# A change to a kernel

A Trainium2 kernel in raw Bass. Each change is traced through the code before it is run; then its result is given, and at the end why.

## The inputs

From the reference program:

~~~python
D_MODEL = 1024
BATCH = 1
SEQ = 2048
DEPTH = 1
HEAD_DIM = 64
N_HEADS_A = 8
N_KV_A = 2
N_HEADS_B = 8
D_A = N_HEADS_A * HEAD_DIM
D_KV_A = N_KV_A * HEAD_DIM
D_B = N_HEADS_B * HEAD_DIM
D_MIX = D_A + D_B
D_IN = D_A + 2 * D_KV_A + 3 * D_B
D_FF = 4 * D_MODEL
D_PLE = 256
GRID_W = 64
ROPE_THETA = 10000.0
ROPE_HALF = HEAD_DIM // 2
Q_BLOCK = 128
DILATED_PATTERNS = ((128, 1), (512, 4), (2048, 16))
N_BUCKETS = 32
MAX_DISTANCE = 1024
EPS = 1e-6
NEG_BIG = -1e30
kernel_name = "hymba_axial_gqa_dilated_swa_encoder_layer"
_drawn_inputs = setup_inputs
def setup_inputs(seed: int = 0) -> dict:
    key = jax.random.key(seed)
    ks = jax.random.split(key, 20)
    nrm = lambda k, shape, scale: jax.random.normal(k, shape, jnp.float32) * scale
    gain = lambda k, shape: 1.0 + 0.05 * jax.random.normal(k, shape, jnp.float32)
    return {
        "x": nrm(ks[0], (BATCH, SEQ, D_MODEL), 1.0),
        "p": nrm(ks[1], (DEPTH, BATCH, SEQ, D_PLE), 1.0),
        "w_in": nrm(ks[2], (DEPTH, D_MODEL, D_IN), D_MODEL ** -0.5),
        "g_attn_pre": gain(ks[3], (DEPTH, D_MODEL)),
        "g_q": gain(ks[4], (DEPTH, HEAD_DIM)),
        "g_k": gain(ks[5], (DEPTH, HEAD_DIM)),
        "g_out_a": gain(ks[6], (DEPTH, D_A)),
        "g_out_b": gain(ks[7], (DEPTH, D_B)),
        "w_out": nrm(ks[8], (DEPTH, D_MIX, D_MODEL), D_MIX ** -0.5),
        "g_attn_post": gain(ks[9], (DEPTH, D_MODEL)),
        "rel_bias": nrm(ks[10], (N_BUCKETS, N_HEADS_B), 0.5),
        "g_mlp_pre": gain(ks[11], (DEPTH, D_MODEL)),
        "w_ff1": nrm(ks[12], (DEPTH, D_MODEL, D_FF), D_MODEL ** -0.5),
        "w_ff2": nrm(ks[13], (DEPTH, D_FF, D_MODEL), D_FF ** -0.5),
        "g_mlp_post": gain(ks[14], (DEPTH, D_MODEL)),
        "g_ple": gain(ks[15], (DEPTH, D_MODEL)),
        "w_ple_gate": nrm(ks[16], (DEPTH, D_MODEL, D_MODEL), D_MODEL ** -0.5),
        "w_ple_proj": nrm(ks[17], (DEPTH, D_PLE, D_MODEL), D_PLE ** -0.5),
    }
def setup_inputs(seed=0):
    import zlib
    import numpy as np
    out = dict(_drawn_inputs(seed))
    spreads = {}
    factors = {'g_ple': 23.875}
    for name, (base, spread) in spreads.items():
        noise = np.random.default_rng([zlib.crc32(name.encode()), seed]).standard_normal(out[name].shape)
        drawn = base * np.exp(spread * noise) if base else spread * noise
        out[name] = __import__('jax').numpy.asarray(drawn.astype(out[name].dtype))
    for name, factor in factors.items():
        out[name] = (out[name] * factor).astype(out[name].dtype)
    return out
~~~

## The kernel

This version passes the check below. Parts that the changes do not touch are left out, as marked.

~~~python
import math
from contextlib import ExitStack
import numpy as np
import concourse.bass as bass
from concourse import mybir
from concourse.alu_op_type import AluOpType as ALU
F32 = mybir.dt.float32
F32R = mybir.dt.float32r
ACT = mybir.ActivationFunctionType
AXX = mybir.AxisListType.X
P = 128
D = 1024
# ... lines 13 to 16 left out
D_FF = 4096
KD = D // P
BT = 512
TT = BT // P
# ... lines 21 to 26 left out
BANK = 512
CH = 2048
NBIAS = 33
NRAW, NSPL = 3, 2
# ... lines 31 to 35 left out
PAIRS = ((0, 0), (0, 1), (1, 0))
# ... lines 37 to 88 left out
class FeedInputs:
    CW = 1024
# ... lines 91 to 100 left out
    def load_consts(self, sp, gates, gains):
        for i, g in enumerate(gates):
            sp.dma_start(self.gate_in[:, i, :], g).then_inc(self.const_in, 16)
        for i, g in enumerate(gains):
            sp.dma_start(self.g_row[:, i, :], row_broadcast(g)).then_inc(self.const_in, 16)
    def load_w(self, sp, chunks):
        for C, chunk in enumerate(chunks):
# ... lines 108 to 114 left out
def project_phase(nc, x, w_in, g_pre, g_q, g_k, rope, ident_d, rel_bias, onehot, scr, step, ident):
# ... lines 116 to 127 left out
    with ExitStack() as ctx:
# ... lines 129 to 144 left out
        w_sp = [k.sb(f"w_split{h}", [P, NSPL, CH], F32R) for h in range(2)]
# ... lines 146 to 157 left out
        acc, tp, bias_bank = bank[0:4], bank[4:6], bank[6:8]
# ... lines 159 to 164 left out
        tp_done, hi_done, lo_done = (k.sem(n) for n in ("tp_done", "hi_done", "lo_done"))
        w_in_dma = k.sems("w_dma", NRAW)
        w_hi, w_lo, w_used = k.sem("w_hi"), k.sem("w_lo"), k.sem("w_used")
        acc_done, evicted = k.sem("acc_done"), k.sem("evicted")
# ... lines 169 to 178 left out
        def _(sp):
# ... lines 180 to 232 left out
            for n, s in enumerate(w_in_dma):
# ... lines 234 to 236 left out
        def _(pool):
            pool.memset(zrow[:], 0.0).then_inc(pad_out, 1)
            pool.sem_inc(w_lo, NRAW)
            pool.sem_inc(w_used, 1)
# ... lines 241 to 249 left out
            with pool.Fori(0, NBLK // 2) as it:
                for c in range(2 * NCH):
# ... lines 252 to 256 left out
                    else:
                        pool.wait_ge(w_used, it * 8 + 4 * pu + [0, 3, 5, 7].index(prev) + 2)
                    pool.sem_inc(step, 1)
                    pool.tensor_scalar(w_sp[0][:, half, :], w_raw[:, slot, :], 1.0, 0.0, ALU.mult, ALU.add
                                       ).then_inc(w_hi, 1)
                    pool.wait_ge(w_hi, it * (2 * NCH) + c + 1)
                    pool.tensor_tensor(w_sp[1][:, half, :], w_raw[:, slot, :], w_sp[0][:, half, :].bitcast(F32),
                                       ALU.subtract).then_inc(w_lo, 1)
        @block.tensor
        def _(pe):
            def turn(nb, t):
                pe.wait_ge(xn_done, nb * TT + t + 1)
                for half in range(2):
                    if not (isinstance(nb, int) and t == 0):
                        pe.wait_ge(lo_done, (nb * TT + t) * 2 + half - 1)
                    for j in range(4):
                        kk = 4 * half + j
                        mm = pe.transpose(tp[half][:, j * P:(j + 1) * P], xn[:, t % 2, kk * P:(kk + 1) * P], ident[:])
                    mm.then_inc(tp_done, 1)
# ... lines 276 to 279 left out
            with pe.Fori(0, NBLK // 2) as it:
                for u in range(2):
                    b = it * 2 + u
                    for i in range(NCH):
# ... lines 284 to 290 left out
                        w = [h[:, c % NSPL, :].rearrange("p (k n) -> p k n", k=n_k) for h in w_sp]
                        for t in range(TT):
                            if i == 0:
                                pe.wait_ge(lo_done, b * (2 * TT) + 2 * t + 2)
                            if first:
                                pe.wait_ge(evicted, b * (NG * TT) + TT * g + t + 1)
                            for kk in range(n_k):
                                for q, (a, m) in enumerate(PAIRS):
                                    mm = pe.matmul(acc[t][:, 0:width], xT[u][a][:, k0 + kk, t * P:(t + 1) * P],
                                                   w[m][:, kk, :], start=first and kk == 0 and q == 0,
                                                   stop=last and kk == n_k - 1 and q == 2)
                            if last:
                                mm.then_inc(acc_done, 1)
                        if not last:
                            mm.then_inc(w_used, 1)
# ... lines 306 to 315 left out
        def _(act):
# ... lines 317 to 331 left out
            with act.Fori(0, NBLK // 2) as it:
                for u in range(2):
                    b = it * 2 + u
                    for i in range(NCH):
# ... lines 336 to 344 left out
                        if i == NCH - 1 or GROUP_OF[i + 1] != g:
                            for t in range(TT):
                                act.wait_ge(acc_done, b * (NG * TT) + TT * g + t + 1)
                                if g <= 1:
                                    n = (NHA, NKV)[g] * HD
                                    act.wait_ge(qs_free, b * (2 * TT) + TT * g + t + 1)
                                    act.activation((qs, ks)[g][:, t, :], acc[t][:, 0:n], ACT.Copy)
                                    act.wait_ge(sq_free, b * (2 * TT) + TT * g + t + 1)
                                    if g == 1:
                                        act.wait_ge(st_out[t], b * 64 + 16)
                                        act.activation(st[:, t, 0:P], acc[t][:, P:2 * P], ACT.Copy)
                                    act.activation(sq[:, t, 0:n], acc[t][:, 0:n], ACT.Square).then_inc(evicted, 1)
# ... lines 357 to 360 left out
                                else:
                                    m = g - 1
                                    act.wait_ge(st_out[t], b * 64 + 16 + 16 * m)
                                    act.activation(st[:, t, :], acc[t][:], ACT.Copy,
# ... lines 365 to 381 left out
        def _(ve):
# ... lines 383 to 393 left out
            def lo_part(nb, t, par):
                for half in range(2):
                    at = (slice(None), slice(4 * half, 4 * half + 4), slice(t * P, (t + 1) * P))
                    ve.wait_ge(hi_done, (nb * TT + t) * 2 + half + 1)
                    ve.tensor_tensor(xT[par][1][at], tp[half][:].rearrange("p (k n) -> p k n", k=4),
                                     xT[par][0][at].bitcast(F32), ALU.subtract).then_inc(lo_done, 1)
# ... lines 400 to 478 left out
def mixer_a_phase(nc, scr, step, ident, heads, w_ff2, w_late):
    NT = S // P
    G = NHA // NKV
    NC = 2 * G
    NR = 4
    with ExitStack() as ctx:
# ... lines 485 to 506 left out
        score = ctx.enter_context(nc.psum_tensor("mixa_score", [P, 4 * BANK], F32))
        turned = [ctx.enter_context(nc.psum_tensor(f"mixa_turned{i}", [P, BANK], F32)) for i in range(2)]
        out_acc = [ctx.enter_context(nc.psum_tensor(f"mixa_out_acc{i}", [P, BANK], F32)) for i in range(2)]
# ... lines 510 to 516 left out
        t_done, hi_done, lo_done, pv_done = (k.sem(n) for n in ("t_done", "hi_done", "lo_done", "pv_done"))
# ... lines 518 to 534 left out
        def _(sp):
# ... lines 536 to 582 left out
            def store_sums(n):
                sp.wait_ge(wt_done, n * 5 + 5)
                for i, at in enumerate((4, 5, 1, 0, 2)):
# ... lines 586 to 613 left out
        def _(pool):
# ... lines 615 to 619 left out
            pool.sem_inc(lo_done, 2)
# ... lines 621 to 698 left out
        def _(pe):
            def turn_queries(V, g, bank, first=False):
# ... lines 701 to 703 left out
                for h in range(G):
                    mm = pe.transpose(bank[:, h * P:(h + 1) * P], q_in[:, (G * g + h) * P:(G * g + h + 1) * P], ident[:])
                mm.then_inc(qt_done, 1)
            def scores(V, g, c):
# ... lines 708 to 712 left out
                for j in range(2):
                    kc = 2 * half + j
                    at = 2 * (c % 2) + j
                    for part in range(2):
                        mm = pe.matmul(score[:, at * BANK:(at + 1) * BANK], qT[g][:, h, :],
                                       kT[g][part][:, kc * BANK:(kc + 1) * BANK], start=part == 0, stop=part == 1)
                mm.then_inc(sc_done, 1)
            def values(U, g, s):
                half = s // (NT // 2)
                pe.wait_ge(lo_done, U * NT + s + 3)
# ... lines 723 to 726 left out
                for part in range(2):
                    mm = pe.matmul(out_acc[half][:], v_hl[:, s, g, :], pT[part][:, s % NR, :],
                                   start=s % (NT // 2) == 0 and part == 0,
                                   stop=s % (NT // 2) == NT // 2 - 1 and part == 1)
                mm.then_inc(pv_done, 1)
            def fold_out(count, half):
                pe.wait_ge(o_done, count)
                for h in range(G):
                    mm = pe.transpose(out_acc[half][:, h * P:(h + 1) * P], oT[:, half, h * P:(h + 1) * P], ident[:])
                mm.then_inc(fold_done, 1)
# ... lines 737 to 739 left out
            for n in range(2 * NT // 4):
# ... lines 741 to 745 left out
                for j in range(4):
                    mm = pe.transpose(turn_banks[n % 6][:, j * P:(j + 1) * P], k_raw[:, j0 + j, g * P:(g + 1) * P],
                                      ident[:])
                mm.then_inc(kt_done, 1)
# ... lines 750 to 757 left out
            with pe.Fori(0, NT) as it:
                for w in range(2):
                    U = it * 2 + w
                    for s in range(NT):
                        if s in (0, NT // 2):
                            pe.wait_ge(exp_done, U * NC + (G if s == 0 else NC))
                        pe.wait_ge(lo_done, U * NT + s + 1)
                        for h in range(G):
                            mm = pe.transpose(turned[s % 2][:, h * P:(h + 1) * P], prob[w][:, h, s * P:(s + 1) * P],
                                              ident[:])
                        mm.then_inc(t_done, 1)
# ... lines 769 to 784 left out
        def _(act):
# ... lines 786 to 814 left out
            with act.Fori(0, NT) as it:
                for w in range(2):
                    U = it * 2 + w
                    for s in range(NT):
# ... lines 819 to 823 left out
                        elif s % 2 == 0:
# ... lines 825 to 835 left out
        def _(ve):
# ... lines 837 to 863 left out
            with ve.Fori(0, NT) as it:
                for w in range(2):
                    U = it * 2 + w
                    for s in range(NT):
                        ve.wait_ge(hi_done, U * NT + s + 1)
                        ve.tensor_tensor(pT[1][:, s % NR, :], turned[s % 2][:], pT[0][:, s % NR, :].bitcast(F32),
                                         ALU.subtract).then_inc(lo_done, 1)
# ... lines 871 to 884 left out
def mixer_b_phase(nc, scr, step, ident, heads, feed, consts, chunks):
# ... lines 886 to 889 left out
    SLOTS = 4
    with ExitStack() as ctx:
# ... lines 892 to 908 left out
        score = [ctx.enter_context(nc.psum_tensor(f"mixb_score{i}", [P, 2 * BANK], F32)) for i in range(2)]
        turned = [ctx.enter_context(nc.psum_tensor(f"mixb_turned{i}", [P, BANK], F32)) for i in range(2)]
        out_acc = [ctx.enter_context(nc.psum_tensor(f"mixb_out_acc{i}", [P, BANK], F32)) for i in range(2)]
# ... lines 912 to 918 left out
        t_done, hi_done, lo_done, pv_done = (k.sem(n) for n in ("t_done", "hi_done", "lo_done", "pv_done"))
# ... lines 920 to 978 left out
        def _(pool):
# ... lines 980 to 992 left out
            def tables(par):
                near = t_near[:].rearrange("p (v n) -> p v n", v=7)
                for i, v in enumerate((0, 4)):
# ... lines 996 to 1061 left out
        def _(pe):
            def prepare(h, m):
# ... lines 1064 to 1069 left out
                for j in range(4):
                    mm = pe.transpose(pre_banks[m % (6 if first else 2)][:, j * P:(j + 1) * P],
                                      src[:, 4 * (m % 4) + j, :], ident[:])
                mm.then_inc(pre_done, 1)
            def scores(N, par, n):
# ... lines 1075 to 1093 left out
                for part in range(2):
                    t = kT[par][part][:, b * P:b * P + PAD]
                    ends = bass.AP(t.tensor, t.offset, [[SW, P], [SUB, RES], [P + PAD, 2], [1, PAD]])
                    mm = pe.matmul(sc[:, at:at + P], q, ends, start=part == 0, stop=part == 1)
                mm.then_inc(sc_done, 1)
            def turn(N, n):
                pe.wait_ge(exp_done, N + 1)
                for half in range(2):
                    if not (isinstance(N, int) and N == 0):
                        pe.wait_ge(lo_done, N * 2 + half - 1)
                    for j in range(0 if half else first_tile(n), 4):
                        c = 4 * half + j
                        mm = pe.transpose(turned[half][:, j * P:(j + 1) * P], prob[:, n % SLOTS, c * P:(c + 1) * P],
                                          ident[:])
                    mm.then_inc(t_done, 1)
            def values(N, h, par, n):
# ... lines 1110 to 1113 left out
                pe.wait_ge(lo_done, N * 2 + 2)
# ... lines 1115 to 1117 left out
                for c, vt in enumerate(tiles, c0):
                    mm = pe.matmul(out_acc[n % 2][:, 0:2 * P], v_hl[par][:, vt, :],
                                   pT[:, n % 2, c, :, :].rearrange("p h n -> p (h n)"), start=c == c0, stop=c == NK - 1)
                mm.then_inc(pv_done, 1)
            def fold_out(count, n):
                pe.wait_ge(o_done, count)
                for part in range(2):
                    mm = pe.transpose(out_acc[n % 2][:, part * P:(part + 1) * P], oT[:, n % 2, part * P:(part + 1) * P],
                                      ident[:])
                mm.then_inc(fold_done, 1)
# ... lines 1128 to 1200 left out
        def _(ve):
# ... lines 1202 to 1215 left out
            def add_bias(N, par, n):
# ... lines 1217 to 1225 left out
                for i, (a, z, table) in enumerate(parts):
# ... lines 1227 to 1230 left out
            def turned_lo(N, n):
                for half in range(2):
# ... lines 1233 to 1235 left out
                    ve.tensor_tensor(at[:, :, 1, :], turned[half][:, j * P:].rearrange("p (c n) -> p c n", n=P),
                                     at[:, :, 0, :].bitcast(F32), ALU.subtract).then_inc(lo_done, 1)
# ... lines 1238 to 1270 left out
def feed_phase(nc, x, w_ff2, w_tail, pT_d, scr, out, step, ident, feed):
    CW, NR4 = feed.CW, feed.NR4
    NF = 8
    GROUPS = D_FF // (NF * P)
    NP = 7
    HALF = BT // 2
    FF = [c for g in range(GROUPS) for c in
          [("f", g, j) for j in range(NF)] + [("m", g, n, q) for n in range(NP) for q in range(2)]]
# ... lines 1279 to 1282 left out
    ADDS = [(n, t, area, sign) for n in range(NP) for t in range(2) for area, sign in GOES_TO[n]]
    NA = len(ADDS)
    read_by = lambda n, t: max(i for i, a in enumerate(ADDS) if a[:2] == (n, t)) + 1
    same = lambda i: [k for k, a in enumerate(ADDS) if a[1:3] == ADDS[i][1:3]]
    before = lambda i: max([k for k in same(i) if k < i], default=max(same(i)) - NA)
# ... lines 1288 to 1297 left out
    NFF, NG1, NG3, NCHB = len(FF), len(G1), len(G3), len(FF) + len(G1) + len(G3)
# ... lines 1299 to 1305 left out
    with ExitStack() as ctx:
# ... lines 1307 to 1316 left out
        comb = k.sb("comb", [P, 2, NP, 4, HALF], F32R)
        w_raw = k.sb("w_raw", [P, NR4, CW])
        w_sp = feed.w_first + [k.sb(f"w_split{i}", [P, 2, CW], F32R) for i in range(2, NSPL4)]
# ... lines 1320 to 1323 left out
        acc, tp, fb = bank[0:4], bank[4:6], bank[6:8]
        w_dma, out_dma = feed.w_dma, feed.out_dma
        w_hi, w_lo, w_used = k.sem("w_hi"), k.sem("w_lo"), k.sem("w_used")
# ... lines 1327 to 1329 left out
        xn_done, tp_done, hi_done, lo_done = (k.sem(n) for n in ("xn_done", "tp_done", "hi_done", "lo_done"))
        acc_done, ev_act, ev_dve = k.sem("acc_done"), k.sem("ev_act"), k.sem("ev_dve")
# ... lines 1332 to 1339 left out
        zT = [flat(h, 3, 7).rearrange("p (k n) -> p k n", k=KD) for h in range(2)]
# ... lines 1341 to 1343 left out
        mixed = lambda h, m: comb[:, h, 2:NP, m, :]
# ... lines 1345 to 1348 left out
        turn_at = lambda b: 8 + 12 * b
        acc_at = lambda b: 8 + 72 * b
        act_at = lambda b: 8 + 16 * b
        dve_at = lambda b: NA * GROUPS * b
        comb_at = lambda b, g: NCOMB * (1 + GROUPS * b + g)
        step_at = lambda b, g, m: 4 * GROUPS * b + 4 * g + m + 1
# ... lines 1355 to 1364 left out
        def _(sp):
            def load_y(b, row, t):
                if t > 0:
                    sp.wait_ge(xn_done, turn_at(b) + t)
# ... lines 1369 to 1386 left out
            def load_split(C, j, slot):
                if not (isinstance(C, int) and C < NSPL4):
                    sp.wait_ge(w_used, C - NSPL4 + 2)
                sp.dma_start(w_sp[slot][:].bitcast(F32), scr["wG"][j]).then_inc(w_dma[slot], 16)
# ... lines 1391 to 1404 left out
            def body(b, u, end=False):
                row = ((b + 1) % NBLK) * BT
                for i in range(NR4, NFF + NG3 if end else NCHB + NR4):
                    if i < NFF:
                        load_w(b * NFF + i, i, (u * NCHB + i) % NR4)
                    elif i < NCHB:
                        load_split(b * NCHB + (NG1 + i), NG1 + END_AT[i - NFF] if end else i - NFF, (u * NCHB + i) % NR4)
                    else:
                        load_next(b, u, i)
                    if i in LOAD_Y and not end:
                        load_y(b, row, LOAD_Y[i])
                    if i == P_LOAD:
                        if end:
                            sp.wait_ge(p_lo, b + 1)
                        else:
                            sp.wait_ge(xn_done, turn_at(b) + 4)
# ... lines 1421 to 1424 left out
                    if end:
                        continue
                    t = i - (NFF + 7)
# ... lines 1428 to 1430 left out
                    if 1 <= t <= TT:
                        sp.wait_ge(xn_done, turn_at(b) + 4 + t)
# ... lines 1433 to 1446 left out
        def _(pool):
# ... lines 1448 to 1451 left out
            def split(C, slot, nth):
                pool.wait_ge(w_dma[slot], nth * 16)
                pool.wait_ge(w_used, C - NSPL4 + 2)
                pool.sem_inc(step, 1)
                pool.tensor_scalar(w_sp[slot][:, 0, :], w_raw[:, slot, :], 1.0, 0.0, ALU.mult, ALU.add).then_inc(w_hi, 1)
            def low(slot):
                pool.tensor_tensor(w_sp[slot][:, 1, :], w_raw[:, slot, :], w_sp[slot][:, 0, :].bitcast(F32),
                                   ALU.subtract).then_inc(w_lo, 1)
            OWN = NF * GROUPS
            def two_blocks(it):
                for u in range(2):
                    own, ff = 0, 0
                    for i in range(NFF):
                        at = u * NCHB + i
                        slot = at % NR4
                        if FF[i][0] == "m":
                            ff += 1
                            pool.wait_ge(w_hi_ff, it * (4 * NP * GROUPS) + (u * 2 * NP * GROUPS + ff))
                            low(slot)
                        else:
                            own += 1
                            split(it * (2 * NCHB) + (NG1 + at), slot, it * (2 * NCHB // NR4) + (NG1 + at) // NR4 + 1)
                            pool.wait_ge(w_hi, it * (2 * OWN) + (u * OWN + own))
                            low(slot)
            with pool.Fori(0, NBLK // 2 - 1) as it:
                two_blocks(it)
            two_blocks(NBLK // 2 - 1)
        @block.tensor
        def _(pe):
            def turn(i, t):
                pe.wait_ge(xn_done, i + 1)
                for half in range(2):
                    if not (isinstance(i, int) and i == 0):
                        pe.wait_ge(lo_done, i * 2 + half - 1)
                    for j in range(4):
                        kk = 4 * half + j
                        mm = pe.transpose(tp[half][:, j * P:(j + 1) * P], xn[:, t % 2, kk * P:(kk + 1) * P], ident[:])
                    mm.then_inc(tp_done, 1)
            def chunk(C, slot, ready, kind, b, what, xs, end=False):
                pe.wait_ge(*ready)
                first_of_chunk = [True]
                def product(dst, lhs, rhs, start, stop):
                    mm = pe.matmul(dst, lhs, rhs, start=start, stop=stop)
                    if first_of_chunk[0]:
                        mm.then_inc(w_used, 1)
                        first_of_chunk[0] = False
                    return mm
                if kind == "f":
                    g, j = what[0], what[1]
                    if g == 0 and j < 2:
                        pe.wait_ge(prod_done, b * 8 + j + 1)
                    else:
                        pe.wait_ge(f_relu, f_at(b) + (NF * g + j - 1))
                    w = [w_sp[slot][:, h, :].rearrange("p (k n) -> p k n", k=KD) for h in range(2)]
                    for kk in range(KD):
                        for q, (a, m) in enumerate(PAIRS):
                            mm = product(fb[j % 2][:], w[a][:, kk, :], xs[m][:, kk, :],
                                         kk == 0 and q == 0, kk == KD - 1 and q == 2)
                    mm.then_inc(f_done, 1)
                    return
                if kind == "m":
                    g, n, pair = what
                    w = [w_sp[slot][:, h, :].rearrange("p (k n) -> p k n", k=2) for h in range(2)]
                    if pair == 0 and n < 3:
                        pe.wait_ge(c_lo, comb_at(b, g) + ((A_AT(3), P_OF(3), S_OF(3))[n] + 1))
                    for t in range(2):
                        if pair == 0 and g == 0 and n < 2:
                            pe.wait_ge(ev_act, act_at(b) + (2 * n + t - 3))
                        elif pair == 0:
                            pe.wait_ge(ev_dve, dve_at(b) + (NA * (g if n > 1 else g - 1) + read_by((n - 2) % NP if n else NP - 1, t)))
                        for kk in range(2):
                            for q, (a, m) in enumerate(PAIRS):
                                mm = product(acc[2 * (n % 2) + t][:], comb[:, a, n, 2 * pair + kk, t * P:(t + 1) * P],
                                             w[m][:, kk, :], pair == 0 and kk == 0 and q == 0,
                                             pair == 1 and kk == 1 and q == 2)
                        if pair == 1:
                            mm.then_inc(acc_done, 1)
                    return
                g, n, pair = what
                w = [w_sp[slot][:, h, :].rearrange("p (k n) -> p k n", k=2) for h in range(2)]
                src = {"ple": pT}.get(kind, xs)
                freed = lambda t: dve_at(b) + (NA * (GROUPS - 1) + read_by(NP - 1 - t // 2, t % 2))
                first, last = pair == 0, pair == 3 or kind == "ple"
                for t in range(TT):
                    dst = fb[t % 2][:] if kind == "ple" else acc[t][:]
                    if kind == "ple" and end:
                        if n == 0 and t >= 2:
                            pe.wait_ge(ple_kept, t - 1)
                        elif n == 1 and t < 2:
                            pe.wait_ge(ple_kept, t + 3)
                        elif n == 1:
                            pe.wait_ge(prod_done, b * 8 + (t + 5))
                    elif kind == "ple":
                        if not (n == 0 and t < 2):
                            pe.wait_ge(prod_done, b * 8 + (4 * n + t + 1))
                    elif first:
                        if kind == "g1" and n == 0:
                            if b is not None:
# ... lines 1550 to 1557 stand in the diff
                        for q, (a, m) in enumerate(PAIRS):
                            mm = product(dst, src[a][:, 2 * pair + kk, t * P:(t + 1) * P], w[m][:, kk, :],
                                         first and kk == 0 and q == 0, last and kk == 1 and q == 2)
                    if last:
                        mm.then_inc(ple_done if kind == "ple" else acc_done, 1)
            for t in range(TT):
                turn(t, t)
            pe.wait_ge(lo_done, 2 * TT)
            for C, c in enumerate(G1):
# ... lines 1567 to 1572 stand in the diff
                split_in = lambda i: (w_dma[slot(i)], landed(b, u, i))
                pe.wait_ge(lo_done, turn_at(b) * 2)
                for i, c in enumerate(FF):
                    chunk(C + i, slot(i), (w_lo, b * NFF + i + 1), c[0], b, c[1:], xT)
                    if i in TURN_Y and not end:
                        turn(turn_at(b) + TURN_Y[i], TURN_Y[i])
                if end:
                    pe.wait_ge(p_lo, b + 2)
                    for i, c in enumerate(G3_END):
# ... lines 1582 to 1588 stand in the diff
                for i, c in enumerate(G1):
                    chunk(C + (NFF + i), slot(NFF + i), split_in(NFF + i), c[0], b, c[1:], xT)
                    if i in TURN_Z:
                        turn(turn_at(b) + (4 + TURN_Z[i]), TURN_Z[i])
                pe.wait_ge(lo_done, turn_at(b) * 2 + 16)
                pe.wait_ge(p_lo, b + 2)
                for i, c in enumerate(G3):
                    at = NFF + NG1 + i
                    chunk(C + at, slot(at), split_in(at), c[0], b, c[1:], zT)
                    if i in TURN_X:
                        turn(turn_at(b) + (8 + TURN_X[i]), TURN_X[i])
            blocks(pe, body)
        @block.scalar
        def _(act):
            def root(i, slot, parts):
                act.wait_ge(rec_done, i + 1)
                act.activation(rstd[:, slot, 0:parts], rec[:, slot, 0:parts], ACT.Sqrt).then_inc(rt_done, 1)
            def kept(q):
                act.wait_ge(ple_done, (NBLK - 1) * 8 + q + 1)
                act.activation(kept_at(q), fb[q % 2][:], ACT.Copy).then_inc(ple_kept, 1)
            def norms(at, h0, sums_read, between=None):
                def square(n):
                    place, t = SQUARES[n]
                    if place == 1:
                        act.wait_ge(*sums_read(t))
                    else:
                        act.wait_ge(h_done, h0 + (t + 1))
                    if n > 0:
                        act.wait_ge(sq_done, at + n)
                    act.activation(junk[:], (total if place == 1 else res)[:, t, :], ACT.Square,
                                   accum_out=ssq[:, TT + n, 0:1]).then_inc(sq_done, 1)
                for what, n in (("s", 0), ("s", 1), ("r", 0), ("r", 1), ("s", 2), ("s", 3), ("r", 2), ("s", 4), ("r", 3),
                                ("s", 5), ("r", 4), ("r", 5), ("s", 6), ("s", 7), ("r", 6), ("r", 7)):
                    if what == "s":
                        square(n)
                    else:
                        root(at + n, TT + n, 1)
                        if between is not None and n < TT:
                            between(n)
            def y_norm(i, t, loaded, src):
                act.wait_ge(*loaded)
                for part in range(2):
                    at = slice(part * D_AB, (part + 1) * D_AB)
                    ins = act.activation(junk[:, at], src[:, at], ACT.Square, accum_out=ssq[:, t % 4, part:part + 1])
                ins.then_inc(sq_done, 1)
                root(i, t % 4, 2)
            def turned_hi(i, t, gain, dst):
                for half in range(2):
                    act.wait_ge(tp_done, i * 2 + half + 1)
                    for j in range(4):
                        kk = 4 * half + j
                        ins = act.activation(dst[0][:, kk, t * P:(t + 1) * P], tp[half][:, j * P:(j + 1) * P], ACT.Copy,
                                             scale=gate_in[:, gain, kk:kk + 1])
                    ins.then_inc(hi_done, 1)
            def to_total(count, n, t):
                act.wait_ge(acc_done, count)
                act.activation(total[:, t, n * BANK:(n + 1) * BANK], acc[t][:], ACT.Copy).then_inc(ev_act, 1)
            for t in range(TT + 1):
                if t < TT:
                    y_norm(t, t, (out_dma[t], 32), total[:, t, :])
                if t > 0:
                    turned_hi(t - 1, t - 1, 0, xT)
            for n in range(2):
                for t in range(TT):
                    to_total(4 * n + t + 1, n, t)
            norms(4, 0, lambda t: (ev_act, 4 + t + 1))
            for t in range(TT):
                turned_hi(TT + t, t, 1, xT)
            def body(b, u, end=False):
                def weight_hi(i):
                    C, slot = b * NCHB + (NG1 + i), (u * NCHB + i) % NR4
                    act.wait_ge(w_dma[slot], landed(b, u, i))
                    act.wait_ge(w_used, C - NSPL4 + 2)
                    act.activation(w_sp[slot][:, 0, :], w_raw[:, slot, :], ACT.Copy).then_inc(w_hi_ff, 1)
                def mixed_hi(g, m):
                    act.wait_ge(s_step, step_at(b, g, m))
                    act.activation(mixed(0, m), sums[:], ACT.Copy).then_inc(c_hi, 1)
                def hidden_hi(g, j):
                    m, half = j // 2, j % 2
                    F = f_at(b) + (NF * g + j)
# ... lines 1669 to 1677 left out
                for i, c in enumerate(FF):
                    if i + 3 < NFF and FF[i + 3][0] == "m":
# ... lines 1680 to 1684 left out
                    elif c[2:] == (0, 0):
                        mixed_hi(c[1], 3)
                    if i in NORM_Y and not end:
                        t = NORM_Y[i]
                        y_norm(norm_at(b) + t, t, (y_dma, b * 144 + 32 * (t + 1)), y_in)
                    if i in TURN_Y and not end:
                        t = TURN_Y[i]
                        turned_hi(turn_at(b) + t, t, 0, xT)
                    if i == P_AT:
                        act.wait_ge(y_dma, b * 144 + (16 if end else 32 * TT + 16))
                        act.wait_ge(acc_done, acc_at(b) + (2 * NP * (GROUPS - 1) + 2))
                        act.activation(flat(0, 0, 1), y_in[:], ACT.Copy).then_inc(p_hi, 1)
                def gates(n):
                    for t in range(TT):
                        q = 4 * n + t
                        act.wait_ge(acc_done, acc_at(b) + ((56 if end else 64) + q + 1))
                        if n == 1:
                            act.wait_ge(prod_done, b * 8 + (t + 3))
                        act.activation(rl[:, t, :], acc[t][:], ACT.Sigmoid).then_inc(ev_act, 1)
                z_hi = lambda t: turned_hi(turn_at(b) + ((0 if end else 4) + t), t, 2, zT)
                x_hi = lambda t: turned_hi(turn_at(b) + (8 + t), t, 1, xT)
                norms(norm_at(b) + (0 if end else 4), h_at(b), lambda t: (ev_dve, dve_at(b) + (NA * GROUPS - 4 + t + 1)),
                      kept if end else None)
                if end:
# ... lines 1709 to 1730 left out
        def _(ve):
# ... lines 1732 to 1745 left out
            def turned_lo(i, t, gain, dst):
                for half in range(2):
                    ve.wait_ge(hi_done, i * 2 + half + 1)
                    for j in range(4):
                        kk = 4 * half + j
                        at = (slice(None), kk, slice(t * P, (t + 1) * P))
                        ins = ve.scalar_tensor_tensor(out=dst[1][at], in0=tp[half][:, j * P:(j + 1) * P],
                                                      scalar=gate_in[:, gain, kk:kk + 1], in1=dst[0][at].bitcast(F32),
                                                      op0=ALU.mult, op1=ALU.subtract)
                    ins.then_inc(lo_done, 1)
# ... lines 1756 to 1784 left out
            def body(b, u, end=False):
# ... lines 1786 to 1800 left out
                def gathered(g, n):
                    for i, (of, t, (h, cols), sign) in enumerate(ADDS):
                        if of != n:
                            continue
                        at = total[:, 2 * h + t, cols * BANK:(cols + 1) * BANK]
                        ve.wait_ge(acc_done, acc_at(b) + (2 * (NP * g + n) + t + 1))
                        if g == 0 and before(i) < 0:
                            if n == 0:
                                ve.wait_ge(out_dma[2 * h + t], b * 16 + 32)
                            ve.tensor_scalar(at, acc[2 * (n % 2) + t][:], 1.0, 0.0, ALU.mult, ALU.add).then_inc(ev_dve, 1)
                            continue
                        ve.wait_ge(ev_dve, dve_at(b) + (NA * g + before(i) + 1))
                        ve.tensor_tensor(at, at, acc[2 * (n % 2) + t][:], ALU.add if sign > 0 else ALU.subtract
                                         ).then_inc(ev_dve, 1)
                for i, c in enumerate(FF):
# ... lines 1816 to 1829 left out
                    if i in NORM_Y and not end:
                        t = NORM_Y[i]
                        inverse(norm_at(b) + t, t, 2, D_AB)
                        normed(norm_at(b) + t, t, turn_at(b) + t, t, y_in[:], 2)
                    if i in TURN_Y and not end:
                        t = TURN_Y[i]
                        turned_lo(turn_at(b) + t, t, 0, xT)
# ... lines 1837 to 1840 left out
                z_at = turn_at(b) + (0 if end else 4)
                z_lo = lambda t: turned_lo(z_at + t, t, 2, zT)
                x_lo = lambda t: turned_lo(turn_at(b) + (8 + t), t, 1, xT)
                residuals(norm_at(b) + (0 if end else 4), h_at(b), 1, z_at, None, z_lo)
                z_lo(2)
                z_lo(3)
                def outputs(n):
                    for t in range(TT):
                        q = 4 * n + t
                        ve.wait_ge(ev_act, act_at(b) + ((0 if end else 8) + q + 1))
                        if end and n == 0:
# ... lines 1852 to 1857 left out
                        if n == 0 and not end:
                            ve.wait_ge(h2_in[t], b * 16 + 16)
                        at = (slice(None), t, slice(n * BANK, (n + 1) * BANK))
                        ve.tensor_tensor(total[at], fs[:, t % 2, :], (res if end else total)[at], ALU.add
                                         ).then_inc(o_done, 1)
                if end:
# ... lines 1864 to 1866 left out
                residuals(norm_at(b) + 12, h_at(b) + 4, 0, turn_at(b) + 8, b * 16 + 32, x_lo)
# ... lines 1868 to 1872 left out
def chunked(w, half_k, width):
    kk, n = w.shape[0] // P, w.shape[1] // width
    a = w.reshape(kk // half_k, half_k, P, n, width).transpose(3, 0, 2, 1, 4)
# ... lines 1876 to 1887 left out
def bias_constants():
# ... lines 1889 to 1891 left out
    for v, diff in enumerate((-3, -2, -1, None, 1, 2, 3, 0)):
        if diff is None:
            continue
# ... lines 1895 to 1968 left out
~~~

## The check

Each version is built for the chip and then run in the instruction-level simulator with its race detector on. The run must end, and the outputs must be finite and agree with the reference within bounds. A version can fail by a data race, a semaphore race, a deadlock, NaN or inf, wrong values, a read of memory that it has not written, or a refusal by the build. The simulator fills memory that was never written with NaN and refuses most reads of bytes that still belong to an earlier tile.

## Change 1, to the kernel above

~~~diff
--- before.py
+++ after.py
@@ -1550,8 +1550,6 @@
                                 pe.wait_ge(ev_dve, freed(t))
                         elif kind == "g1":
                             pe.wait_ge(ev_act, t + 1 if b is None else act_at(b) + (t + 1))
-                        elif end and n == 0:
-                            pe.wait_ge(ev_dve, freed(t))
                         else:
                             pe.wait_ge(ev_act, act_at(b) + ((-4 if end else 4) + 4 * n + t + 1))
                     for kk in range(2):
@@ -1567,6 +1565,19 @@
                 chunk(C, C % NSPL4, (w_dma[C % NSPL4], 16 * (C // NSPL4 + 1)), c[0], None, c[1:], xT)
             for t in range(TT):
                 turn(TT + t, t)
+            def last_gate(b, t, slots, loaded):
+                pe.wait_ge(ev_dve, dve_at(b) + (NA * (GROUPS - 1) + read_by(NP - 1 - t // 2, t % 2)))
+                for pair in range(4):
+                    if t == 0:
+                        pe.wait_ge(*loaded[pair])
+                    w = [w_sp[slots[pair]][:, h, :].rearrange("p (k n) -> p k n", k=2) for h in range(2)]
+                    for kk in range(2):
+                        for q, (a, m) in enumerate(PAIRS):
+                            mm = pe.matmul(acc[t][:], zT[a][:, 2 * pair + kk, t * P:(t + 1) * P], w[m][:, kk, :],
+                                           start=pair == 0 and kk == 0 and q == 0, stop=pair == 3 and kk == 1 and q == 2)
+                            if t == (TT - 1 if pair else 0) and kk == 0 and q == 0:
+                                mm.then_inc(w_used, 1)
+                mm.then_inc(acc_done, 1)
             def body(b, u, end=False):
                 C = b * NCHB + NG1
                 slot = lambda i: (u * NCHB + i) % NSPL4
@@ -1582,7 +1593,11 @@
                         if i == 1:
                             for t in range(TT):
                                 turn(turn_at(b) + t, t)
-                            pe.wait_ge(lo_done, turn_at(b) * 2 + 8)
+                                pe.wait_ge(lo_done, turn_at(b) * 2 + 2 * t + 2)
+                                last_gate(b, t, [slot(NFF + 1 + pair) for pair in range(4)],
+                                          [split_in(NFF + 1 + pair) for pair in range(4)])
+                        if 1 <= i <= 4:
+                            continue
                         chunk(C + (NFF + i), slot(NFF + i), split_in(NFF + i), c[0], b, c[1:], zT, True)
                     return
                 pe.wait_ge(lo_done, turn_at(b) * 2 + 8)
~~~

### Trace

1. Hunks.
 - Hunk 1 removes the branch `elif end and n == 0: pe.wait_ge(ev_dve, freed(t))` in `chunk`. It touches semaphore `ev_dve` and banks `acc[t]`.
 - Hunk 2 adds `last_gate`, which uses `ev_dve`, `w_dma`, `w_used`, `acc_done`, `acc[0..3]`, `zT` and `w_sp`.
 - Hunk 3, in the `end` body at `i == 1`, interleaves `turn`, a per-t wait on `lo_done`, and `last_gate`. It skips `chunk` for i = 1..4.

2. What are items 1 to 4 of `G3_END`? The list itself is left out, so the printed waits must fix it.
 - A gate reads `zT`, which exists only after the turns at i = 1, so item 0 is not a gate.
 - `ple` with n = 1, t = 2 waits `prod_done, b*8 + 7`. The non-end wait of `b*8+3` for n = 0, t = 2 shows a starting offset of 2, so 7 means five products, including n = 1, t = 0. That product needs the n = 1 gate, so `ple` n = 1 comes after it.
 - Gate n = 1 waits `ev_act, act_at(b) + t + 1`, the n = 0 sigmoid.
 - The order is therefore `ple` 0, four gate-0 pairs, four gate-1 pairs, `ple` 1. `start` at pair 0 and `stop` at pair 3 fix the ends of the pair order, and i = 1..4 are pairs 0..3.

3. Hunk 1: does any caller still need the removed branch? With `end`, `ple` is caught by an earlier branch. Gate n = 0 now runs only in `last_gate`, whose first line waits `dve_at(b) + (NA*(GROUPS-1) + read_by(NP-1-t//2, t%2))`, the same expression as `freed(t)`. Gate n = 1 falls to `-4 + 4 + t + 1`, as before. The wait has moved and is not lost.
 For t = 0,1 it names n = 6, whose bank is `acc[2*(6%2)+t]` = acc[0], acc[1]. For t = 2,3 it names n = 5, giving acc[2], acc[3]. These are the right banks.

4. Slot count. `slot` in the pool and on SP is taken mod `NR4`, on PE mod `NSPL4`, and both index `w_sp`, so they agree. `nth` uses `(NG1+at)//NR4` with slot `at % NR4`, so NR4 divides NG1 = 8. `2*NCHB//NR4` must be exact with NCHB = 88 + 8 + 10 = 106, and 212 is not divisible by 8. `w_first` plus `range(2, NSPL4)` then points to 4; the value line itself is left out.

5. Can all four weight pairs be resident during t = 0, or is there a deadlock? `load_split` waits `w_used >= C - 2`, meaning chunk C-3 has started.
 - Pair 0 (i=1) needs the chunk at FF position NFF-2 started.
 - Pair 1 needs NFF-1.
 - Pair 2 needs `ple` 0.
 - Pair 3 (i=4) needs pair 0's first matmul.

 At t = 0 PE waits `loaded[0]`, issues pair 0 with its `w_used` increment (`TT - 1 if pair else 0` is 0 for pair 0), then reaches the waits for pairs 1, 2 and 3. The increment comes ahead of `loaded[3]`, so the load is released.
 SP's other end-mode wait, at `P_LOAD`, feeds the copy at `P_AT` in the FF loop, before these iterations. No cycle appears.

6. Does a later load overwrite weights still being read? Pairs 1..3 increment at t = 3, kk = 0, q = 0.
 - Load i = 5 reuses pair 0's slot and waits for i = 2's increment. That is pair 1's first matmul at t = 3, after pair 0's last read.
 - Load i = 6 waits for pair 2 at t = 3, after pair 1's last read.
 - Load i = 7 waits for pair 3's, likewise after pair 2's last read.
 - Load i = 8 waits for chunk i = 5's first matmul, after all of `last_gate`.

 The Trainium skill's TensorE page states that MATMULs start and end in program order, and only LDWEIGHTS is pulled ahead. Weights are the moving operand here, so completion of that matmul covers the earlier reads. The total stays one increment per chunk: 1 at t = 0 plus 3 at t = 3. Subsequent counts agree.

7. `w_dma` ambiguity: PE waits on each slot's value at t = 0, and the next load on that slot is issued no earlier than t = 3. Only one DMA per semaphore can meet the wait.

8. `lo_done`: turn number T = turn_at(b)+t has half increments 2T+1 and 2T+2. The wait `turn_at(b)*2 + 2*t + 2` gives +2, +4, +6, +8, both halves of turn t. The last equals the removed `+ 8`. `z_at` for `end` is `turn_at(b) + 0`, matching.

9. Could PE now wait for `z_lo(t)` while DVE waits for turn t+1? The old `turn(1)` half 1 already waited `lo_done >= 2T`, that is both halves of turn 0, before its final `tp_done`. DVE's `z_lo(0)` runs both halves in one call, and overwriting `xn[1]` needs all of turn 1. So DVE could never have needed a completed turn 1 before `z_lo(0)`. The same holds for t = 1, 2, and `z_lo(3)` follows `z_lo(2)` in the printed lines.
 The added holds before turn 1, `freed(0)` and the weight loads, rest on DVE's FF work and SP, both earlier. ACT's `kept` waits only on `ple` 0, complete on PE before the turns. This closes.

10. ACT order: the lines after `if end:` are left out. In the old order gate 0 completed only after `lo_done + 8`, so ACT must have issued `z_hi(3)` before `gates(0)`. Now gate t can finish earlier without needing ACT's sigmoid: `last_gate(0..3)` use four different banks and none waits on `ev_act`. No new cycle.

11. New order: PE reads `zT[a][:, kk, 0:128]` for t = 0 before ACT and DVE write columns 128:256 for t = 1. Is there shared memory? Each write is `kk, t*P:(t+1)*P`, a 128-element run, and each read the same form with the smaller t. The bytes are disjoint.
 Banks: transposes and their readers use `tp` (bank 4,5), gates use bank 0..3. The Trainium skill's PSUM page makes a collision a matter of one bank and quadrant; these differ.

12. Earlier `acc_done`: `gates(0)` writes `rl` after `acc_done`, now possibly before `z_lo(3)`. The FF readers of `rl` on DVE precede `residuals`, and `z_lo` reads only `tp`, `gate_in` and `zT[0]`. ACT is also behind `z_hi(3)`. DVE `outputs(0)` comes after `z_lo(3)` on its own queue. Some buffer aliases are left out, but pair 3 already overlapped with these writes before.

13. Accumulation: per t, `start` at pair 0, kk 0, q 0; `stop` at pair 3, kk 1, q 2; same order of sums as before. `acc_done` rises once per t, in t order, as `56 + q + 1` expects. The `w_used` and `acc_done` increments fall on different matmuls. `mm`, `slot` and `split_in` are bound before use. F32R operands and widths of 512 are as in `product`.

14. Weighing: no fault was found on the printed lines. The riskiest access is the load of pair 3 into `ple` 0's slot while t = 0 is in progress; it is closed by `if t == (TT - 1 if pair else 0)`, which releases it early and protects the other slots until t = 3. The remaining doubt is the left-out list order, slot count and ACT tail. The forecast is that the version passes.

Verdict before the run: it passes the check (chance of passing: 88 in 100).

### Result

The version passed the check.

## Why change 1 passed

A near version deadlocked:

~~~text
DeadlockException: Deadlock detected!
simulate(): machine quiescent with 37 timeline(s) still parked — deadlock:
  core 0 I-10595: parked on SemWait { wait: SyncWait { sync_type: semaphore, id: 216, ant_name: Some("feed_w_used"), wait_mode: sem_ge_imm, wait_value: Some(416), wait_reg: None }, receive_overhead_ns: 0 }
  core 0 I-20551: parked on SemWait { wait: SyncWait { sync_type: semaphore, id: 185, ant_name: Some("feed_w_dma2"), wait_mode: sem_ge_imm, wait_value: Some(1680), wait_reg: None }, receive_overhead_ns: 29 }
[cut]
~~~

From that version to this one:

~~~diff
--- before.py
+++ after.py
@@ -1576,5 +1576,5 @@
                             mm = pe.matmul(acc[t][:], zT[a][:, 2 * pair + kk, t * P:(t + 1) * P], w[m][:, kk, :],
                                            start=pair == 0 and kk == 0 and q == 0, stop=pair == 3 and kk == 1 and q == 2)
-                            if t == TT - 1 and kk == 0 and q == 0:
+                            if t == (TT - 1 if pair else 0) and kk == 0 and q == 0:
                                 mm.then_inc(w_used, 1)
                 mm.then_inc(acc_done, 1)
~~~

The change could most easily have broken at t = 0. `last_gate` must hold all four weight pairs there, and pair 3's load needs a slot that `ple` 0 used. With NCHB = 106, NG1 = 8 and NFF = 88, pairs 0 to 3 are chunks 415 to 418. `load_split` waits `w_used >= C - NSPL4 + 2`. For C = 418 that is 416, the value reached when chunk 415, pair 0, gives its increment. PE waits `loaded[3]` before it can leave t = 0.

The near version gave every increment at `t == TT - 1`. The parked wait on `feed_w_used` for 416 is likely SP's load of pair 3. The parked wait on `feed_w_dma2` for 1680 is likely PE's wait for that load: 418 % 4 = 2 and (418 // 4 + 1) * 16 = 1680. Each wait needs the other.

`t == (TT - 1 if pair else 0)` lets pair 0 increment before PE reaches `loaded[3]`. Pairs 1 to 3 keep the late increment, which still protects the slots: the load after pair 3 waits for 417, pair 1's first matmul at t = 3, issued after pair 0's last read. The Trainium skill's TensorE page says MATMULs start and end in program order. The count stays one per chunk. The deciding rule comes from the code, and the message confirms its numbers.

On a chip. No chip run of this version is shown, and a pass in the simulator leaves that open.

The trace in hindsight. The forecast was right. Step 5 decided it: pair 3's load needs pair 0's first matmul, which increments at t = 0 ahead of `loaded[3]`. Step 6 closed the opposite risk, an early overwrite. 

Step 4 inferred four slots although the value line is left out; the near run's 416, slot 2 and 1680 bear that out. Step 2 inferred the order of `G3_END`, and the same numbers fit pair 3 as chunk 418. Steps 10 and 12 rested partly on left-out ACT and DVE lines and buffer aliases, and step 5 on the unprinted value of `P_LOAD`; the pass settles these doubts for the simulator only.

To carry over. When a loop interchange makes one pass hold several streamed chunks at once, compute for each load the release count it waits for, and check that PE gives that increment before PE waits for that load. Then check that the early release does not free a slot that later passes still read.
